# A change to a kernel

A Trainium2 kernel in raw Bass. Each change is traced through the code before it is run; then its result is given, and at the end why.

## The inputs

From the reference program:

~~~python
D_MODEL = 2048
BATCH = 1
SEQ = 256
DEPTH = 2
MEM_LEN = 256
HEAD_DIM = 128
MIX_W = D_MODEL
MEM_HEADS = 4
MEM_W = MEM_HEADS * HEAD_DIM
POOL_W = MIX_W - MEM_W
POOL_WINDOWS = (2, 4, 8, 16)
POOL_GROUPS = len(POOL_WINDOWS)
POOL_GC = POOL_W // POOL_GROUPS
NSA_W = MIX_W - MEM_W
NSA_HEADS = NSA_W // HEAD_DIM
NSA_KV_HEADS = 4
NSA_GROUP = NSA_HEADS // NSA_KV_HEADS
NSA_KV_W = NSA_KV_HEADS * HEAD_DIM
CMP_LEN = 32
CMP_STRIDE = 16
CMP_HID = 256
SEL_LEN = 64
SEL_TOPK = 16
WINDOW = 512
Q_CHUNK = 32
ROT_DIM = HEAD_DIM // 4
ROPE_THETA = 500000.0
NORM_EPS = 1e-6
FORCE_SCORE = 1e4
NEG_INF = -1e30
DEPTH_2 = 1
CHUNK = 64
Q_BLOCK = 128
HEAD_DIM_2 = 64
N_HEADS_DIFF = D_MODEL // (4 * HEAD_DIM_2)
N_HEADS_SB = D_MODEL // (4 * HEAD_DIM_2)
N_HEADS_CH = D_MODEL // (4 * HEAD_DIM_2)
DIFF_WIDTH = N_HEADS_DIFF * 2 * HEAD_DIM_2
SB_WIDTH = N_HEADS_SB * HEAD_DIM_2
CH_WIDTH = N_HEADS_CH * HEAD_DIM_2
MIX_WIDTH = DIFF_WIDTH + SB_WIDTH + CH_WIDTH
LEFT_CHUNKS = 8
def setup_inputs(seed=0):
    out = dict(first_inputs(seed))
    for name, value in second_inputs(seed + 1).items():
        if name != "x":
            out[name + "_2"] = value
    return out
def setup_inputs(seed=0):
    import zlib
    import numpy as np
    out = dict(_drawn_inputs(seed))
    spreads = {}
    factors = {'mem_norm_g': 8.0,
     'kv_norm_g': 5.76,
     'lambda_q2_2': 8.0,
     'lambda_k2_2': 7.136,
     'diff_subln_2': 2.77,
     'sb_norm_2': 2.828,
     'ch_norm_2': 2.772,
     'conv_b_2': 7.008,
     'cmp_pe': 5.885,
     'lambda_q1_2': 64.0,
     'lambda_k1_2': 8.0,
     'ffn_norm_2': 3.381}
    for name, (base, spread) in spreads.items():
        noise = np.random.default_rng([zlib.crc32(name.encode()), seed]).standard_normal(out[name].shape)
        drawn = base * np.exp(spread * noise) if base else spread * noise
        out[name] = jnp.asarray(drawn.astype(out[name].dtype))
    for name, factor in factors.items():
        out[name] = (out[name] * factor).astype(out[name].dtype)
    return out
~~~

## The kernel

This version passes the check below. Parts that the changes do not touch are left out, as marked.

~~~python
from contextlib import ExitStack
import math
import numpy as np
import concourse.bass as bass
from concourse import mybir
F32 = mybir.dt.float32
F32R = mybir.dt.float32r
I32 = mybir.dt.int32
BF16 = mybir.dt.bfloat16
ALU = mybir.AluOpType
ACT = mybir.ActivationFunctionType
AX = mybir.AxisListType
D = 2048
T = 256
KT = 16
# ... lines 16 to 49 left out
        which = 1 if n in ("blk", "tri", "sbn", "sbm") else 2 if n in ("dd", "chm") else 0
# ... lines 51 to 78 left out
class Queue:
# ... lines 80 to 92 left out
    def play(self, en, eng, sems):
        seen = {}
        for fn, after, sem, inc in self.q[en]:
            need = {}
            stack = list(after)
# ... lines 98 to 112 left out
class Slots:
    def __init__(self, aps):
        self.aps = aps
        self.free = [None] * len(aps)
        self.k = 0
    def take(self):
        i = self.k % len(self.aps)
        self.k += 1
        return i, self.aps[i], self.free[i]
def program(nc, A, out):
# ... lines 123 to 125 left out
    with ctx:
        def alloc(stack, name, shape, dt=F32):
            return stack.enter_context(nc.sbuf_tensor("s_" + name, shape, dt))
# ... lines 129 to 133 left out
        X = fix("x", [128, KT, T])
# ... lines 135 to 147 left out
        YT = [fix(f"yt{i}", [128, T]) for i in range(2)]
        ZT = [fix(f"zt{i}", [128, T]) for i in range(2)]
        ETW = fix("et", [128, 2, T])
        ET = [ETW[:, i, :] for i in range(2)]
        LAM = fix("lam", [64, 8])
        LV = fix("lamv", [128, 4])
        yts, zts, ets = Slots(YT), Slots(ZT), Slots(ET)
        psg = [ctx.enter_context(nc.psum_tensor(f"psg{i}", [128, 512], F32)) for i in range(2)]
        pss = ctx.enter_context(nc.psum_tensor("pss", [128, 2, 512], F32))
        pst = ctx.enter_context(nc.psum_tensor("pst", [128, 2, 512], F32))
        pso = [ctx.enter_context(nc.psum_tensor(f"pso{i}", [128, 512], F32)) for i in range(2)]
        GB = Slots(psg)
        SB = Slots([pss])
        TB = Slots([pst])
        OB = Slots(pso)
        MB = Slots([pss[:, i, :] for i in range(2)])
# ... lines 164 to 203 left out
        def start(gen):
            active.append(gen)
        ticking = [False]
        def tick():
# ... lines 208 to 210 left out
            for g in list(active):
# ... lines 212 to 216 left out
        def later(n, g):
            for _ in range(n):
                yield
            yield from g
# ... lines 221 to 233 left out
        def b_unit(bank, free, u, k0, first, last, xh, xl, xtok, n, mw=128):
# ... lines 235 to 250 left out
        def gemm_b(units, xh, xl, xtok, evac, n=T, banks=GB, mw=128):
            i, bank, free = banks.take()
            total = sum(u[1] for u in units)
            k = 0
            for m, u in enumerate(units):
                c, tok = b_unit(bank, free, u, k, m == 0, m == len(units) - 1, xh, xl, xtok, n, mw)
                k += u[1]
                if k == total:
                    banks.free[i] = evac(bank[:, 0:n], tok)
                release(c, tok)
            return tok
        def gemm_group(tiles, xh, xl, xtok, evacs, hook=None):
            g = [GB.take() for _ in range(2)]
            if len(tiles) > 2:
                ti, tb, tfree = TB.take()
                g += [(0, tb[:, i, :], tfree) for i in range(2)]
            last = len(tiles[0]) - 1
            toks = []
            for n in range(last + 1):
                for p, units in enumerate(tiles):
# ... lines 271 to 273 left out
                    if n == last:
# ... lines 275 to 277 left out
                        else:
                            toks.append(t)
                            TB.free[ti] = toks
# ... lines 281 to 284 left out
        def gemm_a(units, w, xh, xl, xtok, evac, tiles=2, slots=GB):
            banks = [slots.take() for _ in range(tiles)]
            total = sum(u[1] for u in units)
            k = 0
            for ap, nk in units:
# ... lines 290 to 293 left out
                toks = []
                for n, (kk, t) in enumerate(steps):
                    def f(e, k=k + kk, kk=kk, t=t, r=r):
                        ws = slice(kk * w, kk * w + w)
                        o = banks[t][1][:, 0:w]
# ... lines 299 to 302 left out
                    after = [lo_tok[c] if n == 0 else None, xtok(k + kk)] + ([b[2] for b in banks] if k == 0 and n == 0 else [])
                    if n == len(steps) - 1 or (done and kk == nk - 1):
                        tok = op("pe", f, after)
                        toks.append(tok)
# ... lines 307 to 309 left out
                if done:
                    for t in range(tiles):
                        slots.free[banks[t][0]] = evac(t, banks[t][1][:, 0:w], toks[t])
# ... lines 313 to 324 left out
        RY = alloc(phase[0], "ry", [128, 2, KT, T], F32R)
        ph_rh = ExitStack()
        RH = alloc(ph_rh, "rh", [128, 2, KT, T], F32R)
# ... lines 328 to 330 left out
        COS = alloc(ph_kv, "cos", [32, T])
        SIN = alloc(ph_kv, "sin", [32, T])
# ... lines 333 to 336 left out
        SC = Slots([alloc(ph0, f"sc{i}", [128, 2, 256]) for i in range(2)])
        PT = Slots([alloc(ph0, f"pt{i}", [128, 512]) for i in range(2)])
        QM = alloc(ph0, "qm", [128, 4, T])
        ph00 = ExitStack()
        MEM = alloc(ph00, "mem", [128, KT, T])
# ... lines 342 to 358 left out
        def loads():
            nonlocal l_con, l_pos, l_lam
# ... lines 361 to 382 left out
        psq = Slots(PSQ)
# ... lines 384 to 398 left out
        def norm_rows(parts, atok, rb, ecol, *war):
            i, bank, free = OB.take()
# ... lines 401 to 407 left out
            t, OB.free[i] = refine(rb, bank[:, 0:T], w[:, :], EPV[ecol] * D, t, wfree)
            zts.free[wi] = t
            return t
        def norm_cols(parts, atok, rc, ecol, *war):
            i, bank, free = OB.take()
# ... lines 413 to 419 left out
            t, OB.free[i] = refine(rc, bank[:, 0:2], CW[:, 0:2], EPV[ecol] * D, t)
# ... lines 421 to 431 left out
        def silu_gate(bank, tok, rb, rtok, dst, dfree, got):
            zi, z, zfree = zts.take()
            ei, ee, efree = ets.take()
            a = op("dve", lambda e: e.scalar_tensor_tensor(z[:, :], bank, 0.5, rb, ALU.mult, ALU.mult), tok, rtok, zfree)
            def rest():
# ... lines 437 to 441 left out
                ets.free[ei] = d
# ... lines 443 to 457 left out
        def pair_softmax(sb, mtok, src, sc, cfree, sfree_tok):
            si, sv, sfree = stat()
            negmax(sv[:, 4:6], 2, src[:, :, 0:128], mtok, sfree)
            mt = negmax(sv[:, 6:8], 2, src[:, :, 128:384], mtok, sfree)
            yield
            for t, (a, b) in enumerate(CSEG):
                for h in range(2):
                    i = 2 * t + h
                    et = op("act", lambda e, i=i, h=h, a=a, b=b: e.activation(sc[:, h, a:b], src[:, h, a:b], ACT.Exp,
                                                                              bias=sv[:, 4 + i:5 + i], accum_out=sv[:, 8 + i:9 + i]), mt, cfree)
# ... lines 468 to 470 left out
            rt = op("dve", lambda e: e.reciprocal(sv[:, 12:16], sv[:, 8:12]), et)
            return si, sv, rt
        def transposed(srcs, tok, pieces, width, sc_i):
            n = len(srcs)
            ti, tb, tfree = TB.take()
# ... lines 476 to 481 left out
            SC.free[sc_i] = m
            pi, pt, pfree = PT.take()
            pt = pt[:, 0:n * width].rearrange("p (a b) -> p a b", a=n)
            t = op("act", lambda e: e.activation(pt, tb[:, 0:n, 0:width], ACT.Copy), m, pfree)
            TB.free[ti] = t
# ... lines 487 to 489 left out
        def mem_head(j, q, qtok, mk, mv, kvtok, zs, zi, zslots, ztok, yj, R, *war):
# ... lines 491 to 498 left out
            ci, sc, cfree = SC.take()
            scf = sc[:, :, :].rearrange("p a b -> p (a b)")
            si, sv, sfree = stat()
            mt = negmax(sv[:, 4:6], 2, s_b[:, :].rearrange("p (t w) -> p t w", t=2), m, sfree)
            yield
            for i in range(2):
                et = op("act", lambda e, i=i: e.activation(scf[:, i * T:i * T + T], s_b[:, i * T:i * T + T], ACT.Exp, bias=sv[:, 4 + i:5 + i],
                                                           accum_out=sv[:, 8 + i:9 + i]), mt, cfree)
            MB.free[s_i] = et
            yield
            rt = op("dve", lambda e: e.reciprocal(sv[:, 12:14], sv[:, 8:10]), et)
            nt = normalize([(scf[:, i * T:i * T + T], sv[:, 12 + i:13 + i]) for i in range(2)], rt)
# ... lines 511 to 515 left out
            o_i, o_b, o_free = OB.take()
# ... lines 517 to 520 left out
            PT.free[pi] = m
            yi, y, yfree = yts.take()
            yt = op("dve", lambda e: e.tensor_tensor(y[:, :], o_b[:, 0:T], zs, ALU.mult), m, ztok[0], yfree)
            OB.free[o_i] = yt
# ... lines 525 to 532 left out
            s = 2.0 ** (math.floor(math.log2(rest)) - 7)
            parts.append(math.floor(rest / s) * s)
            rest -= parts[-1]
        parts.append(rest)
        small = {}
        def trig(dst, shift, after):
            t = op("dve", lambda e: e.tensor_scalar(PK[:, :], PF[:, :], 1.0 / tau, shift / tau, ALU.mult, ALU.add), after)
            t = op("dve", lambda e: e.tensor_scalar(PK[:, :], PK[:, :], BIG, None, ALU.add), t)
            t = op("dve", lambda e: e.tensor_scalar(PK[:, :], PK[:, :], BIG, None, ALU.subtract), t)
            yield
            src = PF
            for c in parts:
                t = op("dve", lambda e, s=src, c=c: e.scalar_tensor_tensor(PR[:, :], PK[:, :], -c, s[:, :], ALU.mult, ALU.add), t)
                if src is PR:
                    yield
                src = PR
            if shift:
                t = op("dve", lambda e: e.tensor_scalar(PR[:, :], PR[:, :], shift, None, ALU.add), t)
            t = op("dve", lambda e: e.tensor_scalar(PR[:, :], PR[:, :], 3.1415925, -3.1415925, ALU.min, ALU.max), t)
            yield
            small["t"] = op("act", lambda e: e.activation(dst[:, :], PR[:, :], ACT.Sin), t)
            yield
        LAM0 = 0.8 - 0.6 * math.exp(-0.3 * 0)
        def setup_gen():
            small["cmb"] = op("dve", lambda e: e.tensor_copy(CMB[:, :], con("cm", 128)), l_con)
            small["idb"] = op("dve", lambda e: e.tensor_copy(IDB[:, :], ident), l_con)
            t = op("dve", lambda e: e.tensor_copy(PF[:, :], PI[:, :]), l_pos)
            t = op("dve", lambda e: e.tensor_scalar(PF[:, :], PF[:, :], con("inv", 1, 32), None, ALU.mult), t, l_con)
            yield
            yield from trig(COS, math.pi / 2, t)
            small["cos"] = small["t"]
            yield from trig(SIN, 0.0, small["cos"])
            tables()
            small["sin"] = op("dve", lambda e: e.tensor_scalar(SIN[:, :], SIN[:, :], con("sgn", 1, 32), None, ALU.mult), small["t"])
            a = op("dve", lambda e: e.tensor_tensor(LAM[:, 4:6], LAM[:, 0:4:2], LAM[:, 1:4:2], ALU.mult), l_lam)
            yield
            li, lb, lfree = OB.take()
            m = op("pe", lambda e: e.matmul(lb[:, 0:2], ones[0:64, :], LAM[:, 4:6], start=True, stop=True), a, lfree, t_eps)
            b = op("act", lambda e: e.activation(LV[:, 0:2], lb[:, 0:2], ACT.Exp), m)
            OB.free[li] = b
            yield
            b = op("dve", lambda e: e.tensor_scalar(LV[:, 2:3], LV[:, 1:2], LAM0, None, ALU.subtract), b)
            small["lam"] = op("dve", lambda e: e.tensor_tensor(LV[:, 3:4], LV[:, 2:3], LV[:, 0:1], ALU.subtract), b)
        NLAM = LV[:, 3:4]
# ... lines 577 to 587 stand in the diff
                yield
            parts = [(ones, ACC[0][:, :])]
            rm["t"] = norm_rows(parts, mt, RB[0][:, :], 0)
            yield
            rm["c"] = norm_cols(parts, mt, RC[0][:, :], 0)
            yield
            for j in range(4):
                ktoks[j] = op("dve", lambda e, j=j: e.tensor_tensor(K[:, j, :], K[:, j, :], RB[0][:, :], ALU.mult), rm["t"], ktoks[j])
                if j % 2:
                    yield
        def mem_kv(l, R, toks, MK, MV):
            ev = []
            if l == 0:
                start(mem_norm(MK, ev))
            def xt(k):
                return toks[k]
            def k_evac(j):
                def evac(bank, tok):
                    if l == 0:
                        t = op("dve", lambda e: e.tensor_copy(MK[:, j, :], bank), tok)
                    else:
                        t = op("dve", lambda e: e.tensor_tensor(MK[:, j, :], bank, RB[0][:, :], ALU.mult), tok, rm["t"])
                    ev.append(t)
                    return t
                return evac
            gemm_group([b_units(f"mk{l}", j) for j in range(4)], half(R, 0), half(R, 1), xt, [k_evac(j) for j in range(4)])
            def evac(t, bank, tok):
                k = v_copy(t, MV[:, t, :], bank, RC[0][:, t:t + 1], tok, rm["c"])
                ev.append(k)
                return k
            last = gemm_a([(A[f"mv{l}"][u], 2) for u in range(8)], 512, half(R, 0), half(R, 1), xt, evac)
            return last, ev
        m1 = {}
        start(spread([lambda j=j: m1.__setitem__(j, scaled_split(j, MEM[:, j, :], l_mem[j], vec("mg1", j), RY)) for j in range(KT)], 1))
        last0, kv0 = mem_kv(0, RH, m0, MK0, MV0)
        xt_ = None
        for j in range(KT):
            xt_ = square_into(ACC[1][:, :], j == 0, X[:, j, :], l_x[j], xt_)
        h0 = {}
        start(spread([lambda j=j: h0.__setitem__(j, scaled_split(j, X[:, j, :], l_x[j], vec("ng0", j), RH, last0)) for j in range(KT)], 1))
        start(setup_gen())
        last1, kv1 = mem_kv(1, RY, m1, MK1, MV1)
        while "lam" not in small:
            tick()
        r0 = norm_rows([(ones, ACC[1][:, :])], xt_, RB[1][:, :], 0)
        mem_done = [m0, list(m1.values()), mt, small["sin"], small["cos"]]
        ph00.close()
        UB = Slots([alloc(ph0, f"ub{i}", [128, 3, T]) for i in range(2)])
        P1 = alloc(ph0, "pp0", [128, 3, T])
        P2 = alloc(ph0, "pp1", [128, 3, T])
        RP = Slots([alloc(ph0, f"rp{i}", [128, 2, 3, T], F32R) for i in range(2)])
        ZS = Slots([alloc(ph0, f"zs{i}", [128, T]) for i in range(4)])
# ... lines 640 to 653 left out
        def u_group(g):
            ui, ub, ufree = UB.take()
            got = []
            for i in range(3):
                def evac(bank, tok, i=i):
                    t = op("dve", lambda e: e.tensor_tensor(ub[:, i, :], bank, rb, ALU.mult), tok, r0, ufree, mem_done)
                    got.append(t)
                    return t
                gemm_b(b_units("ain", 3 * g + i), *H0, xt0, evac)
            t = list(got)
            src, win, sh = ub, WINS[g], 1
            bufs = [P1, P2]
            n = 0
            while sh < win:
                dst = bufs[n % 2]
                op("pool", lambda e, s=src, d=dst, sh=sh: e.tensor_copy(d[:, :, 0:sh], s[:, :, 0:sh]), t, pp_free[0], mem_done)
                t = op("pool", lambda e, s=src, d=dst, sh=sh: e.tensor_tensor(d[:, :, sh:T], s[:, :, sh:T], s[:, :, 0:T - sh], ALU.add),
                       t, pp_free[0], mem_done)
                src = dst
                sh *= 2
                n += 1
            dst = bufs[n % 2]
            tab = con("ipool", 64)[:, 16 * g:16 * g + 16].unsqueeze(1).broadcast_to([128, 3, 16])
            op("pool", lambda e, s=src, d=dst: e.tensor_tensor(d[:, :, 0:16], s[:, :, 0:16], tab, ALU.mult), t, l_con, pp_free[0])
            t = op("pool", lambda e, s=src, d=dst: e.tensor_scalar(d[:, :, 16:T], s[:, :, 16:T], 1.0 / win, None, ALU.mult), t, pp_free[0])
            t = op("pool", lambda e, d=dst: e.tensor_tensor(d[:, :, :], d[:, :, :], ub[:, :, :], ALU.subtract), t)
            UB.free[ui] = t
            rp_of[g] = (dst, t)
        def rp_split(g):
            dst, t = rp_of[g]
            ri, rp, rfree = RP.take()
            hi = op("act", lambda e, d=dst: e.activation(rp[:, 0, :, :], d[:, :, :], ACT.Copy), t, rfree, mem_done)
            lo = op("pool", lambda e, d=dst: e.tensor_tensor(rp[:, 1, :, :], d[:, :, :], rp[:, 0, :, :].bitcast(F32), ALU.subtract), hi, t, rfree, mem_done)
            pp_free[0] = lo
            rp_of[g] = (ri, rp, lo)
        def z_tile(name, j, H, xt, rbx, rtok):
            zi, zs, zfree = ZS.take()
            got = []
            def evac(bank, tok):
                return silu_gate(bank, tok, rbx, rtok, zs[:, :], [zfree, mem_done], got)
            last = gemm_b(b_units(name, j), *H, xt, evac)
            return zi, zs[:, :], got, last
        def pool_group(g):
            ri, rp, rtok = rp_of[g]
            z = [z_tile("ain", 12 + 3 * g + i, H0, xt0, rb, r0) for i in range(3)]
            for a, nt in ((0, 2), (2, 1)):
# ... lines 700 to 706 stand in the diff
                            e.matmul(b[:, 0:T], WH[:, r, w], rp[:, 0, k, :], start=(k == 0), stop=False)
                            e.matmul(b[:, 0:T], WH[:, r, w], rp[:, 1, k, :], start=False, stop=False)
                            m = e.matmul(b[:, 0:T], WL[:, r, w], rp[:, 0, k, :], start=False, stop=(k == 2))
                        return m
                    tok = op("pe", f, lo_tok[c], rtok, free)
                    zi, zs, zt, _ = z[i]
                    while not zt:
                        assert active
                        tick()
                    yi, y, yfree = yts.take()
# ... lines 717 to 723 stand in the diff
        def zm_head(name, j, jm, H, xt, rbx, rtok, q, qtok, mk, mv, kvtok, R, *war):
            zi, zs, zt, last = z_tile(name, j, H, xt, rbx, rtok)
            start(mem_head(jm, q, qtok, mk, mv, list(kvtok), zs, zi, ZS, zt, 12 + jm, R, *war))
            return last
        u_group(0)
        for j in range(4):
            zm_head("ain", 28 + j, j, H0, xt0, rb, r0, QM, qmt[j], MK0, MV0, kv0, RY, last1)
        rp_split(0)
        u_group(1)
        pool_group(0)
        rp_split(1)
        u_group(2)
        pool_group(1)
        rp_split(2)
        u_group(3)
        pool_group(2)
        rp_split(3)
        pool_group(3)
        last_h0 = ("pe", Q.n["pe"])
        def y_of(toks):
            def f(k):
                while k not in toks:
                    assert active
                    tick()
                return toks[k]
            return f
        def residual(name, R, post, order=(0, 1), units=None, ytoks=None, xh=None, xl=None, early=4):
            last = None
            xh, xl = xh or half(R, 0), xl or half(R, 1)
            yt = y_of(ytoks)
            def x_evac(j, done):
                def evac(bank, tok):
                    t = op("dve", lambda e: e.tensor_tensor(X[:, j, :], bank, X[:, j, :], ALU.add), tok, x_free[j])
                    if done:
                        post(j, t)
                    else:
                        x_free[j] = [t]
                    return t
                return evac
            us = [b_units(name, j) if units is None else units(j) for j in range(KT)]
            for n, m in enumerate(order):
                for j in range(early):
                    k0 = sum(u[1] for u in us[j][:m])
                    gemm_b([us[j][m]], lambda k, k0=k0: xh(k0 + k), lambda k, k0=k0: xl(k0 + k), lambda k, k0=k0: yt(k0 + k), x_evac(j, n == len(order) - 1))
            for j in range(early, KT):
                last = gemm_b(us[j], xh, xl, yt, x_evac(j, True))
            return last
        x_free = [[h0[j], xt_] for j in range(KT)]
        hkv = {}
        sq = [None]
        def post_kv(j, t):
            hkv[j] = scaled_split(j, X[:, j, :], t, vec("kvg", j), RH, last_h0)
            sq[0] = square_into(ACC[0][:, :], j == 0, X[:, j, :], t, sq[0], rm["t"])
        last_w0 = residual("wo0", RY, post_kv, ytoks=y_tok)
        w0_end = [("pe", Q.n["pe"]), ("act", Q.n["act"]), ("dve", Q.n["dve"])]
        rr1 = {}
        def r1_hook():
            tables()
            parts = [(ones, ACC[0][:, :])]
            rr1["t"] = norm_rows(parts, sq[0], RB[0][:, :], 0, w0_end)
            def cols_gen():
                yield
                rr1["c"] = norm_cols(parts, sq[0], RC[1][:, :], 0, w0_end)
            start(cols_gen())
        ph0_done = [("pe", Q.n["pe"]), ("act", Q.n["act"]), ("dve", Q.n["dve"]), ("pool", Q.n["pool"])]
        ph0.close()
        phb = ExitStack()
        SC = Slots([alloc(phb, f"bsc{i}", [128, 2, 384]) for i in range(2)])
        PT = Slots([alloc(phb, f"bpt{i}", [128, 768]) for i in range(2)])
        KS = alloc(phb, "ks", [128, 4, T])
        KW = alloc(phb, "kw", [128, 4, T])
        VS = alloc(phb, "vs", [128, 2, 512])
# ... lines 796 to 803 stand in the diff
        VC = alloc(phc1, "vc", [128, 4, T])
        ZF = Slots([alloc(phc1, "zf0", [128, 4, 128])])
        ZB = Slots([alloc(phc1, f"zb{i}", [128, 2, 4, 128], F32R) for i in range(2)])
# ... lines 807 to 829 stand in the diff
        def kv_tiles(base, dst, roped, sink, hook=None):
            got = []
            def k_evac(j):
                def evac(bank, tok):
                    t = op("dve", lambda e: e.tensor_tensor(dst[:, j, :], bank, rb1, ALU.mult), tok, rr1["t"], ph0_done)
                    got.append(t)
                    return t
                return evac
            for j in range(4):
                if hook is not None:
                    if j == 0:
                        gemm_group([b_units("wkv", base + i) for i in range(4)], *HN, xkv, [k_evac(i) for i in range(4)], hook)
                else:
                    gemm_b(b_units("wkv", base + j), *HN, xkv, k_evac(j))
                if roped and j % 2:
                    start(rope_gen(dst[0:32, j - 1:j + 1, :], COS[:, :], SIN[:, :], got[-2:], sink, 2, T))
            sink.extend(got)
        def v_tiles(name, dst, sink):
            def evac(t, bank, tok):
                k = v_copy(t, dst[:, t, :], bank, RC[1][:, t:t + 1], tok, rr1["c"], ph0_done)
                sink.append(k)
                return k
            return gemm_a([(A[name][u], 2) for u in range(8)], 512, *HN, xkv, evac)
        kct, vct, kst, kwt, vst, vwt = [], [], [], [], [], []
        kv_tiles(0, KC, False, kct, r1_hook)
        r1 = rr1["t"]
        h1 = {}
        x_now = ("dve", Q.n["dve"])
        def h1_tiles(a, b):
            start(spread([lambda j=j: h1.__setitem__(j, scaled_split(j, X[:, j, :], x_now, vec("ng1", j), RY, last_w0)) for j in range(a, b)], 1))
        h1_tiles(0, 8)
        kv_tiles(4, VC, False, vct)
        for i in range(2):
            op("pool", lambda e, i=i: e.memset(ZB.aps[i][:, :, :, :].bitcast(F32), 0.0), ph0_done)
        zz = op("pool", lambda e: e.memset(ZF.aps[0][:, :, :], 0.0), ph0_done)
        hc_free = [None]
        cmp_tok = []
        SB.free[0] = list(MB.free)
        def compress():
          for w, (Z, ztk) in enumerate(((KC, kct), (VC, vct))):
              zb_tok = {}
              zb_ap = {}
              zb_slot = {}
              zb_pool = {}
# ... lines 874 to 897 left out
              gi, bank_, gfree = TB.take()
# ... lines 899 to 901 left out
                  r = c % NR
                  for i in range(4):
                      def f(e, m=m, i=i, r=r, bank=bank, zb_ap=zb_ap):
                          ws = slice(i * 256, i * 256 + 256)
                          zb = zb_ap[m]
                          e.matmul(bank[:, 0:T], zb[:, 0, i, :], WH[:, r, ws], start=(m == 0 and i == 0), stop=False)
                          e.matmul(bank[:, 0:T], zb[:, 0, i, :], WL[:, r, ws], start=False, stop=False)
                          return e.matmul(bank[:, 0:T], zb[:, 1, i, :], WH[:, r, ws], start=False, stop=(m == 7 and i == 3))
                      if i == 3:
                          tok = op("pe", f)
                      else:
                          quiet("pe", f, [lo_tok[c], zb_tok[m], gfree if m == 0 else None] if i == 0 else [])
                  ZB.free[zb_slot[m]] = tok
                  if m + 2 < 8:
                      split_zb(m + 2)
                  if m + 3 < 8:
                      make_zb(m + 3)
                  release(c, tok)
                  yield
              yield
              zi, HC, zfree = zts.take()
              ei, HE, efree = ets.take()
              a = op("act", lambda e, bank=bank, HE=HE: e.activation(HE[:, :], bank[:, 0:T], ACT.Tanh, scale=0.5), tok, efree)
              yield
              b = op("dve", lambda e, HE=HE: e.tensor_scalar(HE[:, :], HE[:, :], 1.0, 0.5, ALU.add, ALU.mult), a)
              b = op("dve", lambda e, bank=bank, HE=HE, HC=HC: e.tensor_tensor(HC[:, :], bank[:, 0:T], HE[:, :], ALU.mult), b, tok, zfree)
              ets.free[ei] = b
              TB.free[gi] = b
              yield
              ti, tb_, tfree = SB.take()
              tb = tb_[:, 0, :]
              def f(e, tb=tb, HC=HC):
                  e.transpose(tb[:, 0:128], HC[:, 0:128], ident)
                  return e.transpose(tb[:, 128:256], HC[:, 128:256], ident)
              m_ = op("pe", f, b, tfree)
              zts.free[zi] = m_
              tv = tb[:, 0:T].rearrange("p (a b) -> p a b", a=2)
              hi = op("act", lambda e, tv=tv: e.activation(HT[:, 0, :, :], tv, ACT.Copy), m_, hc_free[0], ph0_done)
              lo = op("dve", lambda e, tv=tv: e.tensor_tensor(HT[:, 1, :, :], tv, HT[:, 0, :, :].bitcast(F32), ALU.subtract), hi, m_, hc_free[0])
              SB.free[ti] = lo
              yield
              if w == 0:
                  def evac(bank, tok):
                      t = op("dve", lambda e: e.tensor_copy(KCMP[:, :, :].rearrange("p h n -> p (h n)"), bank), tok, ph0_done)
# ... lines 946 to 952 stand in the diff
                      cmp_tok.append(k)
                      return k
                  hc_free[0] = gemm_a([(A["cw2"][1], 2)], 128, lambda k: HT[:, 0, k, :], lambda k: HT[:, 1, k, :], lambda k, lo=lo: lo, evac, tiles=1, slots=OB)
        zz_list = zz
        start(compress())
        kv_tiles(8, KS, True, kst)
        kv_tiles(12, KW, True, kwt)
        v_tiles("wvs", VS, vst)
        h1_tiles(8, KT)
        last_hn = v_tiles("wvw", VW, vwt)
        drain()
        x_used = [[hkv[j], h1[j], sq[0]] for j in range(KT)]
        cmp_done = [hc_free[0], ("dve", Q.n["dve"]), ("act", Q.n["act"]), ("pool", Q.n["pool"])]
        phc1.close()
        QN = alloc(phb, "qn", [128, 12, T])
        QM1 = alloc(phb, "qm1", [128, 4, T])
        PCT = alloc(phb, "pct", [128, 3, T])
        php = ExitStack()
        PCS = alloc(php, "pcs", [128, 2, 3, 4, 32])
        H1 = (half(RY, 0), half(RY, 1))
        xt1 = y_of(h1)
        qtok = {j: [] for j in range(12)}
        got = {}
        for j in range(12):
            def evac(bank, tok, j=j):
                t = op("dve", lambda e: e.scalar_tensor_tensor(QN[:, j, :], bank, SCALE, rb1, ALU.mult, ALU.mult), tok, r1, cmp_done)
                got[j] = t
                qtok[j].append(t)
                return t
            gemm_b(b_units("bq", j), *H1, xt1, evac)
            if j % 2:
                sink = qtok[j - 1]
                start(rope_gen(QN[0:32, j - 1:j + 1, :], COS[:, :], SIN[:, :], [got[j - 1], got[j]], sink, 2, T))
        gts = []
        def gate_evac(bank, tok):
            zi, z, zfree = zts.take()
            a = op("dve", lambda e: e.tensor_tensor(z[0:36, :], bank[0:36, :], rb1[0:36, :], ALU.mult), tok, r1, zfree)
            def rest():
                yield
                o_i, o_b, o_free = OB.take()
                def f(e):
                    for t in range(2):
                        m = e.transpose(o_b[:, 36 * t:36 * t + 36], z[0:36, t * 128:t * 128 + 128], ident[0:36, 0:36])
                    return m
                m = op("pe", f, a, o_free)
                zts.free[zi] = m
                gf = GT[:, :, :].rearrange("p t c -> p (t c)")
                b = op("act", lambda e: e.activation(gf, o_b[:, 0:72], ACT.Exp, scale=-1.0), m)
                OB.free[o_i] = b
                yield
                b = op("dve", lambda e: e.tensor_scalar(gf, gf, 1.0, None, ALU.add), b)
                gts.append(op("dve", lambda e: e.reciprocal(gf, gf), b))
            start(rest())
            return a
        gemm_b([(A["bgate"][0], 16)], *H1, xt1, gate_evac, mw=36)
        qm1t = []
        for j in range(4):
            def evac(bank, tok, j=j):
                t = op("dve", lambda e: e.scalar_tensor_tensor(QM1[:, j, :], bank, SCALE, rb1, ALU.mult, ALU.mult), tok, r1, cmp_done)
# ... lines 1012 to 1018 stand in the diff
                def f(e):
                    for t in range(2):
                        for h in range(12):
                            o = (t * 12 + h) * 16
                            m = e.matmul(s_b[:, 0, o:o + 15], QN[:, h, t * 128:t * 128 + 128], KCMP[:, h // 3, 0:15], start=True, stop=True)
                    return m
                m = op("pe", f, allq, cmp_tok, s_free)
                ci, sc_, cfree = SC.take()
                sc = sc_[:, :, :].rearrange("p a b -> p (a b)")
                sv = s_b[:, 0, 0:384].rearrange("p (t h n) -> p t h n", t=2, h=12)
                cv = sc[:, 0:384].rearrange("p (t h n) -> p t h n", t=2, h=12)
                for t in range(2):
                    ca = con("ca", 32)[:, t * 16:t * 16 + 15].unsqueeze(1).broadcast_to([128, 12, 15])
                    a = op("dve", lambda e, t=t, ca=ca: e.tensor_tensor(cv[:, t, :, 0:15], sv[:, t, :, 0:15], ca, ALU.add), m, cfree)
                SB.free[s_i] = a
                st = sc[:, 384:408].rearrange("p (t h) -> p t h", t=2)
                a = op("dve", lambda e: e.tensor_reduce(st, cv[:, :, :, 0:15], AX.X, ALU.max), a)
                for t in range(2):
                    b = op("dve", lambda e, t=t: e.tensor_tensor(cv[:, t, :, 0:15], cv[:, t, :, 0:15],
                                                                 st[:, t, :].unsqueeze(2).broadcast_to([128, 12, 15]), ALU.subtract), a)
                for t in range(2):
                    a = op("act", lambda e, t=t: e.activation(cv[:, t, :, 0:15], cv[:, t, :, 0:15], ACT.Exp), b)
                a = op("dve", lambda e: e.tensor_reduce(st, cv[:, :, :, 0:15], AX.X, ALU.add), a)
                a = op("dve", lambda e: e.reciprocal(sc[:, 384:408], sc[:, 384:408]), a)
                g0 = GT[:, :, 0:36:3]
                a = op("dve", lambda e: e.tensor_tensor(st, st, g0, ALU.mult), a, gts)
                for t in range(2):
                    c01 = con("c01", 32)[:, t * 16:t * 16 + 15].unsqueeze(1).broadcast_to([128, 12, 15])
                    b = op("dve", lambda e, t=t, c=c01: e.tensor_tensor(cv[:, t, :, 0:15], cv[:, t, :, 0:15], c, ALU.mult), a)
                for t in range(2):
                    for r in range(3):
                        a = op("dve", lambda e, t=t, r=r: e.tensor_tensor(PCS[:, t, r, :, 0:15], cv[:, t, r:12:3, 0:15],
# ... lines 1051 to 1057 stand in the diff
                    for r in range(3):
                        for t in range(2):
                            n = 2 * r + t
                            o = t0[:, n * 128:n * 128 + 128] if n < 4 else t1[:, (n - 4) * 128:(n - 3) * 128]
                            m = e.transpose(o, PCS[:, t, r, :, :].rearrange("p g n -> p (g n)"), ident)
                    return m
                m = op("pe", f, pcs_tok, t0f)
                pf = PCT[:, :, :].rearrange("p r q -> p (r q)")
                a = op("act", lambda e: e.activation(pf[:, 0:512], t0[:, :], ACT.Copy), m, cmp_done)
                b = op("act", lambda e: e.activation(pf[:, 512:768], t1[:, 0:256], ACT.Copy), m, cmp_done)
                TB.free[t0i] = b
                pct_tok = b
        php.close()
        ZS = Slots([alloc(phb, f"bzs{i}", [128, T]) for i in range(4)])
        ZS.free = [[cmp_done, pct_tok]] * 4
        def nsa_head(h, zs, zi, zt):
            g, rr = h // 3, h % 3
            s_i, s_b, s_free = SB.take()
            def f(e):
                for i, K in enumerate((KS, KW)):
                    e.matmul(s_b[:, i, 0:128], QN[:, h, 0:128], K[:, g, 0:128], start=True, stop=False)
                    e.matmul(s_b[:, i, 0:128], IDB[:, :], CMB[:, :], start=False, stop=True)
                    e.matmul(s_b[:, i, 128:384], QN[:, h, 128:256], K[:, g, :], start=True, stop=False)
                    m = e.matmul(s_b[:, i, 256:384], IDB[:, :], CMB[:, :], start=False, stop=True)
                return m
            m = op("pe", f, qtok[h - h % 2], qtok[h], kst, kwt, s_free, small["cmb"], small["idb"])
            ci, sc, cfree = SC.take()
            si, sv, rt = yield from pair_softmax(s_i, m, s_b[:, :, 0:384], sc, cfree, None)
            rs = sv[:, 12:16].rearrange("p (t s) -> p t s", t=2)
            rt = op("dve", lambda e: e.tensor_tensor(rs, rs, GT[:, :, 3 * h + 1:3 * h + 3], ALU.mult), rt, gts)
            nt = normalize([(sc[:, i, a:b], sv[:, 12 + 2 * t + i:13 + 2 * t + i]) for t, (a, b) in enumerate(CSEG) for i in range(2)], rt)
            stat_free[si] = nt
            yield
            yield
            pi, pt, ptok = transposed([sc[:, 0, :], sc[:, 1, :]], nt, CPIECE, 384, ci)
            yield
            yield
            o_i, o_b, o_free = OB.take()
            def f(e):
                for i, vv in enumerate((VS, VW)):
                    vs = slice(g * 128, g * 128 + 128)
                    e.matmul(o_b[:, 0:T], vv[:, 0, vs], pt[:, i, 0:256], start=(i == 0), stop=False)
                    e.matmul(o_b[:, 128:T], vv[:, 1, vs], pt[:, i, 256:384], start=False, stop=False)
                ps_ = slice(32 * g, 32 * g + 15)
                return e.matmul(o_b[:, 0:T], VCMP[ps_, :], PCT[ps_, rr, :], start=False, stop=True, tile_position=(32 * g, 0))
            m = op("pe", f, ptok, vst, vwt, cmp_tok, pct_tok, o_free)
            PT.free[pi] = m
            yi, y, yfree = yts.take()
            yt = op("dve", lambda e: e.tensor_tensor(y[:, :], o_b[:, 0:T], zs, ALU.mult), m, zt[0], yfree)
            OB.free[o_i] = yt
# ... lines 1108 to 1141 left out
        phb.close()
        ph_kv.close()
        rfs = {}
        def reff_hook():
# ... lines 1146 to 1148 left out
            def rest():
# ... lines 1150 to 1154 left out
                yield from spread([lambda j=j: x2_one(j) for j in range(KT)], 1)
            start(rest())
        x2 = {}
        def x2_one(j):
            x2[j] = op("dve", lambda e: e.scalar_tensor_tensor(X[:, j, :], X[:, j, :], vec("fing", j), RB[0][:, :], ALU.mult, ALU.mult),
                       rfs["A"], hc[j], sq1[0], sq2[0])
        SB.free[0] = [SB.free[0], list(MB.free)]
        phd = ExitStack()
        SC = Slots([alloc(phd, f"csc{i}", [128, 2, 384]) for i in range(3)])
        PT = Slots([alloc(phd, "cpt0", [128, 768])])
# ... lines 1165 to 1175 left out
        QA = Slots([alloc(phd, f"qa{i}", [128, 2, T]) for i in range(3)])
        for s in (SC, PT, QA):
# ... lines 1178 to 1181 left out
        def late_loads():
# ... lines 1183 to 1185 left out
            c3 = SC.aps[2][:, :, :].rearrange("p a b -> p (a b)")
# ... lines 1187 to 1197 left out
            SC.free[2] = late["bt"]
# ... lines 1199 to 1202 left out
        def proj(name, dst, n, scale, sink, hook=None):
            def p_evac(j):
                def evac(bank, tok):
# ... lines 1206 to 1209 left out
                    sink.append(t)
# ... lines 1211 to 1218 left out
        def proj_v(name, u0, dst, c0, sink):
            def evac(t, bank, tok):
                k = v_copy(t, dst[:, t, c0:c0 + 512], bank, rc2[:, t:t + 1], tok, rfs["c"], ph1_done)
                sink.append(k)
                return k
            gemm_a([(A[name][u0 + u], 2) for u in range(8)], 512, *HCX, xtc, evac)
        def head_norm(o_i, o_b, otok, mat, dim, eps, gcol, const, yj, fast=False):
# ... lines 1226 to 1232 left out
            ei, ee, efree = ets.take()
# ... lines 1234 to 1240 left out
            ets.free[ei] = c
            OB.free[o_i] = c
# ... lines 1243 to 1245 left out
        def ch_pair(pr, toks):
# ... lines 1247 to 1253 left out
            m = op("pe", f, toks, s_free)
            ci, sc, cfree = SC.take()
# ... lines 1256 to 1259 left out
            si, sv, rt = yield from pair_softmax(None, a, sc, sc, None, None)
            nt = normalize([(sc[:, i, a:b], sv[:, 12 + 2 * t + i:13 + 2 * t + i]) for t, (a, b) in enumerate(CSEG) for i in range(2)], rt)
# ... lines 1262 to 1266 left out
            o_i, o_b, o_free = OB.take()
# ... lines 1268 to 1275 left out
            m = op("pe", f, ptok, toks, o_free)
            PT.free[pi] = m
            yield from head_norm(o_i, o_b, m, con2("blk", 128), 64, EPS[:, 0:1], vec("chn", pr), 1.0, 12 + pr)
        def sb_pair(pr, toks):
# ... lines 1280 to 1286 left out
            m = op("pe", f, toks, s_free)
            z = s_b[:, :, 0:384]
            ci, sc, cfree = SC.take()
            c2, s2, c2free = SC.take()
# ... lines 1291 to 1305 left out
            ti, tb, tfree = TB.take()
# ... lines 1307 to 1314 left out
            SC.free[ci] = m
            d = op("dve", lambda e: e.tensor_tensor(s2[:, :, :], s2[:, :, :], tb[:, :, 0:384], ALU.subtract), m, b)
            TB.free[ti] = d
# ... lines 1318 to 1320 left out
            o_i, o_b, o_free = OB.take()
# ... lines 1322 to 1329 left out
            m = op("pe", f, d, toks, o_free)
            SC.free[c2] = m
            yield from head_norm(o_i, o_b, m, con2("blk", 128), 64, EPS[:, 0:1], vec("sbn", pr), 1.0, 8 + pr)
        def diff_head(h, qi, qa, toks, vtok):
# ... lines 1334 to 1343 left out
            m = op("pe", f, toks, s_free, late["ddb"])
            QA.free[qi] = m
            ci, sc, cfree = SC.take()
            si, sv, rt = yield from pair_softmax(s_i, m, s_b[:, :, 0:384], sc, cfree, None)
            rs = sv[:, 12:16].rearrange("p (t s) -> p t s", t=2)
            nl = op("dve", lambda e: e.tensor_scalar(rs[:, :, 1], rs[:, :, 1], NLAM, None, ALU.mult), rt, small["lam"])
            n1 = normalize([(sc[:, 1, a:b], sv[:, 13 + 2 * t:14 + 2 * t]) for t, (a, b) in enumerate(CSEG)], nl)
            yield
            for t, (p, q) in enumerate(CSEG):
                w = op("dve", lambda e, t=t, p=p, q=q: e.scalar_tensor_tensor(sc[:, 0, p:q], sc[:, 0, p:q], sv[:, 12 + 2 * t:13 + 2 * t], sc[:, 1, p:q],
                                                                              ALU.mult, ALU.add), rt, n1)
# ... lines 1355 to 1359 left out
            o_i, o_b, o_free = OB.take()
# ... lines 1361 to 1365 left out
            PT.free[pi] = m
            yield from head_norm(o_i, o_b, m, ones, 128, EPS[:, 1:2], vec("subln", 0), 1.0 - LAM0, h, h == 7)
# ... lines 1368 to 1397 left out
        x_free = [x2[j] for j in range(KT)]
# ... lines 1399 to 1412 left out
        GG = Slots([alloc(phf, f"gg{i}", [128, T]) for i in range(2)])
        CV = Slots([alloc(phf, f"cv{i}", [128, T]) for i in range(2)])
        UU = Slots([alloc(phf, f"uu{i}", [128, T]) for i in range(2)])
        HH = Slots([alloc(phf, f"hh{i}", [128, T]) for i in range(2)])
# ... lines 1417 to 1421 left out
        x_free = [[hf[j], sq3[0]] for j in range(KT)]
# ... lines 1423 to 1426 left out
        for hv in range(2):
# ... lines 1428 to 1473 left out
            def post(j, t, hv=hv):
                if hv:
                    if j == KT - 1:
# ... lines 1477 to 1531 left out
def layout(i):
    A = {}
    A["x"] = np.ascontiguousarray(i["x"][0].T.reshape(KT, 128, T).transpose(1, 0, 2))
    A["mem"] = np.ascontiguousarray(i["mem"][0].T.reshape(KT, 128, T).transpose(1, 0, 2))
# ... lines 1536 to 1576 left out
def kernel(**inputs):
    import concourse.bacc as bacc
    from concourse.bass_utils import run_bass_kernel_spmd
# ... lines 1580 to 1582 left out
    out = nc.dram_tensor("out", (128, KT, T), F32, kind="ExternalOutput").ap()
# ... lines 1584 to 1587 left out
~~~

## The check

Each version is built for the chip and then run in the instruction-level simulator with its race detector on. The run must end, and the outputs must be finite and agree with the reference within bounds. A version can fail by a data race, a semaphore race, a deadlock, NaN or inf, wrong values, a read of memory that it has not written, or a refusal by the build. The simulator fills memory that was never written with NaN and refuses most reads of bytes that still belong to an earlier tile.

## Change 1, to the kernel above

~~~diff
--- before.py
+++ after.py
@@ -577,11 +577,21 @@
         mt = None
         m0 = []
         emit_split()
-        for j in range(KT):
+        def m0_one(j):
+            nonlocal mt
             m0.append(scaled_split(j, MEM[:, j, :], l_mem[j], vec("mg0", j), RH))
             mt = square_into(ACC[0][:, :], j == 0, MEM[:, j, :], l_mem[j], mt)
+        for j in range(8):
+            m0_one(j)
             if j in (3, 7):
                 emit_split()
+        def m0_rest():
+            yield
+            for j in range(8, KT):
+                m0_one(j)
+                if j == 11:
+                    yield
+        start(m0_rest())
         rm = {}
         def mem_norm(K, ktoks):
             for _ in range(9):
@@ -700,7 +710,10 @@
                 c = unit(A["wpool"][g, :, a * 384:(a + nt) * 384], nt * 384)
                 r = c % NR
                 for i in range(a, a + nt):
-                    b_i, b, free = OB.take()
+                    banks = TB if i == 2 else OB
+                    b_i, b, free = banks.take()
+                    if i == 2:
+                        b = b[:, 0, :]
                     def f(e, b=b, i=i, a=a, r=r):
                         for k in range(3):
                             w = slice(((i - a) * 3 + k) * 128, ((i - a) * 3 + k + 1) * 128)
@@ -717,7 +730,7 @@
                     t = op("dve", lambda e, b=b, i=i, zs=zs, y=y: e.scalar_tensor_tensor(y[:, :], b[:, 0:T], vec("pscale", 3 * g + i), zs, ALU.mult, ALU.mult),
                            tok, zt[0], yfree, l_vec)
                     ZS.free[zi] = t
-                    OB.free[b_i] = t
+                    banks.free[b_i] = t
                     start(put_y_gen(3 * g + i, y[:, :], yi, t, RY, last1))
                 release(c, tok)
             RP.free[ri] = tok
@@ -796,8 +809,10 @@
         VW = alloc(phb, "vw", [128, 2, 512])
         KCMP = alloc(phb, "kcmp", [128, 4, 32])
         VCMP = alloc(phb, "vcmp", [128, 128])
+        RT = Slots([alloc(phb, "rt0", [32, 2, T])])
+        RTC = Slots([alloc(phb, "rtc", [32, 2, 32])])
         GT = alloc(phb, "gt", [128, 2, 36])
-        for s in (SC, PT):
+        for s in (SC, PT, RT, RTC):
             s.free = [ph0_done] * len(s.free)
         phc1 = ExitStack()
         KC = alloc(phc1, "kc", [128, 4, T])
@@ -807,23 +822,25 @@
         HT = alloc(phc1, "ht", [128, 2, 2, 128], F32R)
         for s in (ZF, ZB):
             s.free = [ph0_done] * len(s.free)
-        def rope(x2, cos, sin, toks, sink, n, w):
+        def rope(x2, cos, sin, toks, sink, n, w, RT):
             o_i, o_b, o_free = OB.take()
             ob = o_b[0:32, 0:n * w]
             m = op("pe", lambda e: e.matmul(ob, con("perm", 32, 32), x2, start=True, stop=True), toks, o_free, l_con)
-            rfree = list(ets.free)
-            rr = ETW[0:32, :, :].rearrange("p a b -> p (a b)")[:, 0:n * w].rearrange("p (a b) -> p a b", a=n)
+            ri, rt, rfree = RT.take()
+            rr = rt[:, :, :].rearrange("p a b -> p (a b)")[:, 0:n * w].rearrange("p (a b) -> p a b", a=n)
             cb = cos.unsqueeze(1).broadcast_to([32, n, w])
             sb_ = sin.unsqueeze(1).broadcast_to([32, n, w])
             a = op("dve", lambda e: e.tensor_tensor(rr, ob.rearrange("p (a b) -> p a b", a=n), sb_, ALU.mult), m, small["sin"], rfree)
             OB.free[o_i] = a
+            yield
             b = op("dve", lambda e: e.tensor_tensor(x2, x2, cb, ALU.mult), m, small["cos"])
+            yield
             c = op("dve", lambda e: e.tensor_tensor(x2, x2, rr, ALU.add), a, b)
-            ets.free[0] = ets.free[1] = c
+            RT.free[ri] = c
             sink.append(c)
         def rope_gen(*a):
             yield
-            rope(*a)
+            yield from rope(*a, RT)
         HN = (half(RH, 0), half(RH, 1))
         xkv = y_of(hkv)
         rb1 = RB[0][:, :]
@@ -946,7 +963,7 @@
                       cmp_tok.append(t)
                       return t
                   hc_free[0] = gemm_b([(A["cw2"][0], 2)], lambda k: HT[:, 0, k, :], lambda k: HT[:, 1, k, :], lambda k, lo=lo: lo, evac, n=128, banks=OB)
-                  rope(KCMP[0:32, :, 0:15], COS[:, 31:256:16], SIN[:, 31:256:16], cmp_tok[:1], cmp_tok, 4, 15)
+                  yield from rope(KCMP[0:32, :, 0:15], COS[:, 31:256:16], SIN[:, 31:256:16], cmp_tok[:1], cmp_tok, 4, 15, RTC)
               else:
                   def evac(t, bank, tok):
                       k = op("dve", lambda e: e.tensor_copy(VCMP[:, :], bank), tok, ph0_done)
@@ -1012,7 +1029,7 @@
                 qm1t.append(t)
                 return t
             gemm_b(b_units("bqm", j), *H1, xt1, evac)
-            if j == 0:
+            if j == 1:
                 pz = op("pool", lambda e: e.memset(PCS[:, :, :, :, :], 0.0), cmp_done)
                 s_i, s_b, s_free = SB.take()
                 allq = [qtok[i] for i in range(12)]
@@ -1051,7 +1068,7 @@
                                                                           st[:, t, r:12:3].unsqueeze(2).broadcast_to([128, 4, 15]), ALU.mult), b, pz)
                 SC.free[ci] = a
                 pcs_tok = a
-            if j == 2:
+            if j == 3:
                 t0i, t01, t0f = TB.take()
                 t0, t1 = t01[:, 0, :], t01[:, 1, :]
                 def f(e):
~~~

### Trace

**Step 1. The hunks.**
- 577: the m0 splits for j = 8..15 move into a generator `m0_rest`. Touches RH, MEM, `ACC[0]`, the list `m0` and the variable `mt`.
- 700/717: the third tile of each pool group uses `TB` (`pst`, first bank) instead of `OB`.
- 796: new SBUF `rt0` [32, 2, 256] and `rtc` [32, 2, 32], freed by `ph0_done`.
- 807: `rope` becomes a generator with two yields, using an RT slot instead of `ETW`.
- 946: compress uses `yield from rope(..., RTC)`.
- 1012/1051: the compressed-score block moves from j == 0 to j == 1, the PCS transpose block from j == 2 to j == 3.

**Step 2. Is `m0[8]` present when first indexed?** `xt(k)` does `return toks[k]` on a list that holds 8 entries when `mem_kv(0, RH, m0, ...)` begins. `gemm_group` is n-major: all four tiles take unit 0, then all take unit 1. The code of `residual`, with `us[j][:m]` and order (0,1), shows two units per tile for its weight, so 8 k-tiles each; `b_units` builds "mk0" too, but its body is left out. Trip n=0 then reads k = 0..7 for four tiles, and n=1 begins at k = 8. The generator needs three ticks: the first reaches the opening `yield`, the second emits 8..11, the third emits 12..15. Four units precede n=1, and if each release ticks once, the third tick has come before `toks[8]`. The tick site itself is in unprinted lines. With one tick per unit the margin is one tick.

**Step 3. Does `mem_norm` see a complete `mt`?** `nonlocal mt` binds the variable of `program`, and `norm_rows(parts, mt, ...)` reads it after nine yields, hence on the tenth tick. `m0_rest` was started earlier, stands earlier in `active`, and ends on its third tick. The `ACC[0]` chain passes `mt` from tile to tile, j = 7 to j = 8 included. `mem_done = [m0, ..., mt, ...]` is formed after the whole of both `mem_kv` calls, so the reuse of MEM waits for all sixteen splits. The later overwrite of RH by `h0` waits on `last0`, the last matmul that read it, and matmuls complete in program order as the Trainium skill's TensorE page states. This hunk is ordered.

**Step 4. Pool tile i == 2 in TB: shape and accumulation.** `b = b[:, 0, :]` comes before `def f(e, b=b, ...)`, so the default captures [128, 512], and `b[:, 0:T]` is 1 KiB inside one bank. The first matmul has `start=(k == 0)`, k=0; the last has `stop=(k == 2)`. No other group is placed in that bank by this code. VectorE reads PSUM with one PSUM input (`b`); `zs` and `y` are SBUF. `banks.free[b_i] = t` returns the slot to the same `Slots` object. For i = 0 and 1 `banks` is OB as before.

**Step 5. Can another taker enter TB before `free` is set?** The slot is taken, the matmul emitted, and then `while not zt: tick()` may run other generators before `banks.free[b_i] = t`. TB has a single slot, so a `transposed` call in such a tick would take the stale `free[0]` and write `pst` under the unread pool result. Who could do so? In this phase only the four `mem_head` generators. They start before `rp_split(0)`; then `u_group(1)` runs three gemms (six units at two each), and `pool_group(0)` runs three z tiles (six more) before its first bank. About a dozen ticks pass after the last head starts, and two pool units surround tile i=2. The printed part of `mem_head` has two yields before normalisation; its start and the lines just before `transposed` are left out. With that many ticks the heads are very probably past their transposes. Further, `zt` for i = 2 is filled by `rest()`, started at the last z evacuation, so the loop spins at most a few ticks, if at all. The exposure is real in form but no taker is shown inside it. By groups 1 to 3 the heads are older still.

**Step 6. RT with one slot across yields.** A rope takes the slot on its second tick and sets `RT.free[ri] = c` on its fourth. Would a second rope take it between? In `kv_tiles(8, ...)` ropes start after j = 1 and j = 3, two gemms apart, so four units at two per tile. Rope one starts at tick 0, takes at 2, frees at 4; rope two starts at 4, takes at 6. From KS j=3 to KW j=1 the gap is the same, and the QN loop also starts one per two tiles. Even two ticks apart would do, since the older generator runs first in `list(active)`. The compress rope uses RTC and runs once, so its slower progress cannot meet RT. `drain()` finishes KS and KW before `QN`.

**Step 7. Rope data order.** `a` writes `rr` after `m` and the slot's `rfree`; `b` writes `x2` after `m`, the matmul that read `x2`; `c` waits on both `a` and `b`, which covers the VectorE read-after-write that the skill says the DRAIN does not make safe. `OB.free[o_i] = a` is set before the first yield, so no PSUM slot is held open. Shapes: 2·256 = 512 fills `rt0` exactly; 4·15 = 60 fits in `rtc`'s 64. Every byte `c` reads from `rr` was written by `a`. The inputs start at partition 0, one quadrant.

**Step 8. Do the readers see the late `c` token?** For KCMP, KS and KW, `drain()` precedes any score. For QN the last rope starts at j = 11. It now needs four ticks. Then come the gate gemm (one unit of 16) and bqm j = 0 and j = 1 (two units each): five ticks before the block at j == 1, against three at j == 0. That move is what has the last rope's `c` emitted before the block that uses `allq`. `gts` needs three ticks after the gate evacuation and is also ready. nsa heads come later still.

**Step 9. The moved blocks.** The PCS transpose at j == 3 is still inside `range(4)`, so `pct_tok` exists before `ZS.free = [[cmp_done, pct_tok]] * 4`, and `php.close()` follows. `SB.take` and `TB.take` there free their slots without a yield between.

**Step 10. ETW and space.** Dropping rope's claim on `ets.free` leaves ETW to users that take their own slots; rope no longer touches those bytes. New space is 2048 + 256 bytes per partition. The total cannot be formed because several allocations are left out. RT's first use waits on `ph0_done`, covering the bytes reused from ph0.

**Step 11. Weighing.** The riskiest new access is the pool matmul into `pst` with the slot open across ticks; the dozen units between the last `mem_head` start and `banks.take()` stand against it, with `banks.free[b_i] = t` closing later takers. The `m0` index has a one-tick margin, and the SBUF growth is small. No certain fault is found; if one is met it would most likely be a race on `pst`, or a build refusal for space. The forecast is a pass.

Verdict before the run: it passes the check (chance of passing: 75 in 100).

### Result

The version passed the check.

## Why change 1 passed

A near version failed with a data race:

~~~text
RaceCondition: Single-core race (core 0)
READ(s_rt0) without proper synchronization with prior op WRITE(s_rt0) which is DVE instruction #434, but this READ is only synchronized with DVE instructions through #432.
Prior Instruction I-22749 : DVE TensorTensor wait:S[q_pe]>=206 out=[dt.float32@s_rt0_set:[[512, 32], [1, 60]]] in=[dt.float32@pso0_set:[[512, 32], [1, 60]], dt.float32@s_sin_set+31:[[256, 32], [0, 4], [16, 15]]] op=AluOpType.mult  update:S[q_dve]++1
[cut]
~~~

From that version to this one:

~~~diff
--- before.py
+++ after.py
@@ -811,6 +811,7 @@
         VCMP = alloc(phb, "vcmp", [128, 128])
         RT = Slots([alloc(phb, "rt0", [32, 2, T])])
+        RTC = Slots([alloc(phb, "rtc", [32, 2, 32])])
         GT = alloc(phb, "gt", [128, 2, 36])
-        for s in (SC, PT, RT):
+        for s in (SC, PT, RT, RTC):
             s.free = [ph0_done] * len(s.free)
         phc1 = ExitStack()
@@ -822,5 +823,5 @@
         for s in (ZF, ZB):
             s.free = [ph0_done] * len(s.free)
-        def rope(x2, cos, sin, toks, sink, n, w):
+        def rope(x2, cos, sin, toks, sink, n, w, RT):
             o_i, o_b, o_free = OB.take()
             ob = o_b[0:32, 0:n * w]
@@ -840,5 +841,5 @@
         def rope_gen(*a):
             yield
-            yield from rope(*a)
+            yield from rope(*a, RT)
         HN = (half(RH, 0), half(RH, 1))
         xkv = y_of(hkv)
@@ -963,5 +964,5 @@
                       return t
                   hc_free[0] = gemm_b([(A["cw2"][0], 2)], lambda k: HT[:, 0, k, :], lambda k: HT[:, 1, k, :], lambda k, lo=lo: lo, evac, n=128, banks=OB)
-                  yield from rope(KCMP[0:32, :, 0:15], COS[:, 31:256:16], SIN[:, 31:256:16], cmp_tok[:1], cmp_tok, 4, 15)
+                  yield from rope(KCMP[0:32, :, 0:15], COS[:, 31:256:16], SIN[:, 31:256:16], cmp_tok[:1], cmp_tok, 4, 15, RTC)
               else:
                   def evac(t, bank, tok):
~~~

The change turns `rope` into a generator that yields between `a`, which fills `rr`, and `c`, which reads it. `RT.free[ri] = c` is set only after both yields. A `Slots` object with one buffer does not refuse a second `take()` in that gap: it returns the same buffer with the older token.

The near version shows this. Its compress rope took `rt0` as well. The printed write, DVE #434, is that rope's `a`: it writes 60 elements and reads `s_sin_set+31`, which matches `SIN[:, 31:256:16]`, n = 4, w = 15. The reader is synchronized only through #432. It is likely the `c` of a KS or KW rope that had filled `rt0` earlier and was suspended; the message does not name it. By the code that `c` waits only on its own `a` and `b`, so its `rr` had been overwritten. Ordering alone would still have left wrong data there (not run).

Here `RTC` gives the compress rope `rtc`, passed as the argument `RT` of `rope`. `rt0` then serves only ropes from `rope_gen`, started two tiles apart; the older one reaches `c` before the next `take()` if each unit ticks once. That tick site is not printed. The deciding rule, that `take()` hands out a slot without checking for an unfinished user, comes from the code.

On a chip. No chip run of this version is shown, and a pass in the simulator leaves that open.

The trace in hindsight. Step 6 decided it: it followed the slot across the yields and closed the compress rope with RTC. One phrase there is false: "its slower progress". From `take()` to `RT.free[ri] = c` both kinds of rope cross two yields, and the compress rope lacks `rope_gen`'s opening yield. The separate buffer is what protects.

Step 11 named the `pst` slot as riskiest; the near run instead points to the shared rope buffer. Steps 2, 5, 6 and 8 rest on one tick per unit, a guess about left-out lines; step 2 also guesses two units per tile for the memory weights. The pass settles, for the simulator, the `m0[8]` index, the `pst` slot and the space.

To carry over. When a helper that holds a one-buffer slot is turned into a generator with yields between `take()` and the setting of `free`, list every generator that can call it in that gap, and check that each overlapping caller has its own buffer.
